# A change to a kernel

A Trainium2 kernel in raw Bass. Each change is traced through the code before it is run; then its result is given, and at the end why.

## The inputs

From the reference program:

~~~python
D_MODEL = 1024
BATCH = 1
SEQ = 512
DEPTH = 2
N_MIXERS = 4
HEAD_DIM = 64
ROPE_THETA = 10000.0
NORM_EPS = 1e-6
PLE_DIM = 256
Q_BLOCK = 128
NEG_INF = -1e30
DIFF_HEADS = D_MODEL // (2 * HEAD_DIM)
DIFF_VDIM = 2 * HEAD_DIM
DIFF_IN = 4 * DIFF_HEADS * HEAD_DIM + DIFF_HEADS * DIFF_VDIM
DIFF_OUT = DIFF_HEADS * DIFF_VDIM
DIFF_LAMBDA_STD = 0.1
NSA_HEADS = D_MODEL // HEAD_DIM
NSA_GROUPS = 4
NSA_CMP_LEN = 32
NSA_CMP_STRIDE = 16
NSA_CMP_HIDDEN = 128
NSA_SLC_BLOCK = 64
NSA_TOPN = 16
NSA_N_LOCAL = 2
NSA_WINDOW = 512
NSA_Q_CHUNK = 16
NSA_FORCE_BONUS = 1e4
NSA_IN = NSA_HEADS * HEAD_DIM + 6 * NSA_GROUPS * HEAD_DIM + 3 * NSA_HEADS
NSA_OUT = NSA_HEADS * HEAD_DIM
MOBA_HEADS = D_MODEL // HEAD_DIM
MOBA_BLOCK = 256
MOBA_TOPK = 3
MOBA_Q_CHUNK = 8
MOBA_IN = 3 * MOBA_HEADS * HEAD_DIM
MOBA_OUT = MOBA_HEADS * HEAD_DIM
DIL_PATTERNS = ((128, 1), (512, 4), (2048, 16))
DIL_HEADS = 8
DIL_Q_BLOCK = 64
DIL_IN = len(DIL_PATTERNS) * 3 * DIL_HEADS * HEAD_DIM
~~~

The reference program's inputs, by name, type and shape:

~~~text
x: float32 [1, 512, 1024]
p: float32 [2, 1, 512, 256]
positions: int32 [1, 512]
norm_gains: float32 [2, 4, 1024]
ple_norm_g: float32 [2, 1024]
ple_gate_w: float32 [2, 1024, 1024]
ple_proj_w: float32 [2, 256, 1024]
ffn_w_up: float32 [2, 1024, 5632]
ffn_conv_w: float32 [2, 3, 5632]
ffn_conv_b: float32 [2, 5632]
ffn_w_down: float32 [2, 2816, 1024]
diff_w_in: float32 [1, 1024, 3072]
diff_w_out: float32 [1, 1024, 1024]
diff_lam_q1: float32 [1, 64]
diff_lam_k1: float32 [1, 64]
diff_lam_q2: float32 [1, 64]
diff_lam_k2: float32 [1, 64]
diff_subln_g: float32 [1, 128]
nsa_w_in: float32 [1, 1024, 2608]
nsa_w_out: float32 [1, 1024, 1024]
nsa_ck_pos: float32 [1, 32, 64]
nsa_ck_w1: float32 [1, 32, 64, 128]
nsa_ck_w2: float32 [1, 128, 64]
nsa_cv_pos: float32 [1, 32, 64]
nsa_cv_w1: float32 [1, 32, 64, 128]
nsa_cv_w2: float32 [1, 128, 64]
moba_w_in: float32 [0, 1024, 3072]
moba_w_out: float32 [0, 1024, 1024]
dil_w_in: float32 [0, 1024, 4608]
dil_w_out: float32 [0, 512, 1024]
~~~

## The kernel

This version passes the check below. Parts that the changes do not touch are left out, as marked.

~~~python
from contextlib import ExitStack, contextmanager
import math
import numpy as np
import concourse.bass as bass
import concourse.mybir as mybir
F32 = mybir.dt.float32
F32R = mybir.dt.float32r
BF16 = mybir.dt.bfloat16
I32 = mybir.dt.int32
ALU = mybir.AluOpType
ACT = mybir.ActivationFunctionType
AX = mybir.AxisListType
P = 128
SEQ = 512
D = 1024
TT = SEQ // P
KT = D // P
HEAD = 64
HALF = D // 2
# ... lines 20 to 27 left out
GROUPS = 4
GHEADS = D // HEAD // GROUPS
ORDER = (0, 3, 1, 2)
DEEP = 3
CMP_LEN = 32
CMP_STRIDE = 16
N_CMP = (SEQ - CMP_LEN) // CMP_STRIDE + 1
N_PAD = 32
# ... lines 36 to 41 left out
PARTS = 4
# ... lines 43 to 59 left out
class Chain:
    def __init__(self, engine, sem):
        self.engine, self.sem, self.base, self.n = engine, sem, 0, 0
    def step(self, ins):
        ins.then_inc(self.sem, 1)
        self.n += 1
# ... lines 66 to 68 left out
    def wait(self, last):
        self.engine.wait_ge(self.sem, self.base + self.n - last)
    @contextmanager
    def loop(self, start, end, per):
        before = self.base + self.n
# ... lines 74 to 78 left out
def trunk(nc, x_in, w_in, const_in, gain_in, conv_in, subln_in, lam_in, pos_in, pT_in, w1_in,
          cpos_in, w2_in, out):
    ctx = ExitStack()
    with ctx:
# ... lines 83 to 85 left out
        nT_hi = sb("nT_hi", [P, KT, SEQ], F32R)
        nT_lo = sb("nT_lo", [P, KT, SEQ], F32R)
# ... lines 88 to 90 left out
        cosT = sb("cosT", [P, SEQ])
        sinT = sb("sinT", [P, SEQ])
# ... lines 93 to 107 left out
        y0 = sb("y0", [P, TT, HALF])
        nm = sb("nm", [P, TT, 2])
# ... lines 110 to 114 left out
        cst = sb("cst", [P, 3, TT * GHEADS])
        def overlay(*parts):
            with ExitStack() as on:
                return [sb(*part, on=on) for part in parts]
        const, pos_i, ang, turn, xn0, red, lam_v, lam_p = overlay(
            ("const", [P, C_ALL], F32), ("pos_i", [P, SEQ], I32), ("ang", [P, SEQ], F32),
            ("turn", [P, SEQ], F32), ("xn0", [P, TT, D], F32), ("red", [P, SEQ], F32), ("lam_v", [P, 4, HEAD], F32), ("lam_p", [P, 2, HEAD], F32))
        (V, oT0_hi, oT0_lo, qT0, qT1, kT0, kT1, sh, t1, pr, amix, pT, o_raw, o_nrm, o_sq) = overlay(
            ("V", [P, TT, D], F32), ("oT0_hi", [P, KT, SEQ], F32R), ("oT0_lo", [P, KT, SEQ], F32R),
            ("qT0", [P, SEQ], F32), ("qT1", [P, SEQ], F32), ("kT0", [P, SEQ], F32), ("kT1", [P, SEQ], F32),
            ("sh", [P, SEQ], F32), ("t1", [P, SEQ], F32),
            ("pr", [P, 2, SEQ], F32), ("amix", [P, 2, SEQ], F32), ("pT", [P, 2, SEQ], F32),
            ("o_raw", [P, TT, P], F32), ("o_nrm", [P, TT, P], F32), ("o_sq", [P, TT, P], F32))
        qT, kT = [qT0, qT1], [kT0, kT1]
        hT_hi, hT_lo = overlay(("hT_hi", [P, FT, SEQ], F32R), ("hT_lo", [P, FT, SEQ], F32R))
        room = ("xn", [P, D], F32)
        xn, pe_raw, pe_hi, pe_lo, sg = overlay(
# ... lines 132 to 156 stand in the diff
        A, B = [banks_a[:, n, :] for n in range(4)], [banks_b[:, n, :] for n in range(4)]
        names = """
        x_in0 x_in1 x_in2 x_in3 consts_in gain_in gpost_in conv_in lamv_in pos_in sub_in
        w_in0 w_in1 w_in2 w_in3 w_hi_done w_lo_done units_done tile_done
        consts_ready rope_in rope_tab lam_sum lam_exp lam_ready
        std_done xn_done xT_done nhi_done nlo_done x_updated
        ysq_done y0_done ystd_done xfirst_done v_done
        qrope_done krope_done scores_done negmax_done probs_done mix_done mixT_done ovar_done orinv_done pT_done pv_done
# ... lines 165 to 174 stand in the diff
        S = {n: ctx.enter_context(nc.semaphore(n)) for n in names}
        block = ctx.enter_context(nc.Block())
        def tok(t):
# ... lines 178 to 183 stand in the diff
            if q == 0:
                return ((A[0], A[1]), (A[2], A[3]), (B[0], B[1]), (B[2], B[3]))[t]
            return (B[2], B[3]) if t == TT - 1 else (B[0], B[1])
        def normed(q, t):
            return xn0[:, t, :] if q == 0 else xn[:, :]
        @block.sync
        def _(sp):
# ... lines 191 to 194 left out
            with sp.Fori(1, UNITS // RAW) as i:
                for r in range(RAW):
                    sp.wait_ge(S["w_lo_done"], i * (PARTS * RAW) + PARTS * (r + 1 - RAW))
                    sp.dma_start(w_raw[r][:, :], w_in[bass.ds(i * RAW + r, 1), :, :].rearrange("a p n -> (a p) n"))\
# ... lines 199 to 207 left out
        def _(pool):
            chain = Chain(pool, S["chain_pool"])
            link = chain.link
            for n, c in enumerate((-0.5, 1.5)):
                link(pool.memset(coef[:, n, :], c))
            def low(k, slot, u1, parts=range(PARTS)):
                pool.wait_ge(S["w_hi_done"], u1)
                for part in parts:
                    cols = slice(part * D // PARTS, (part + 1) * D // PARTS)
                    pool.tensor_tensor(w_lo[slot][:, cols], w_raw[k % RAW][:, cols], w_hi[slot][:, cols].bitcast(F32),
                                       ALU.subtract).then_inc(S["w_lo_done"], 1)
# ... lines 219 to 225 left out
            def o_normed(h):
# ... lines 227 to 229 left out
                for n in range(NEWTON):
                    link(pool.tensor_tensor(e, y, y, ALU.mult))
                    link(pool.tensor_tensor(e, e, v, ALU.mult))
                    link(pool.tensor_tensor(e, e, coef[:, 1, :], ALU.add))
                    last = pool.tensor_tensor(y, y, e, ALU.mult)
                    if n < NEWTON - 1:
                        link(last)
                last.then_inc(S["orinv_done"], 1)
# ... lines 238 to 253 left out
            def weigh(g, n):
                m, c, k = sequence[n]
                qt = ORDER[k]
                width = (qt + 1) * P
                pool.wait_ge(S["gstat_done"], 16 * g + n + 1)
                for j in range(2):
                    cols = gp[:, n % DEEP, j, 0:width]
                    gate = gates[:, qt, bass.ds(12 * g + (3 * (2 * m + j) + 1 + c), 1)]
                    pool.tensor_scalar(cols, cols, grec[:, n % 4, j:j + 1], gate, ALU.mult, ALU.mult)\
                        .then_inc(S["gnorm_done"], 1)
# ... lines 264 to 274 left out
        def _(act):
            chain = Chain(act, S["chain_act"])
            link = chain.link
            def signal(ins, name, value):
                ins.then_inc(S[name], 1)
                act.wait_ge(S[name], value)
            def w_high(u, i=0, per=0):
# ... lines 282 to 286 left out
                act.activation(w_hi[u % RING][:, :], w_raw[u % RAW][:, :], ACT.Copy).then_inc(S["w_hi_done"], 1)
# ... lines 288 to 357 left out
            def mlp(layer, name):
                U = PLAN[name]
                def pair(i, p, peeled):
# ... lines 361 to 462 left out
            def exps(h, p, qt):
                for c in range(2):
# ... lines 465 to 469 left out
                    signal(act.activation((scores, pr[:, qt % 2, 0:n])[c], scores, ACT.Exp,
                                          bias=nm[:, qt, c:c + 1],
                                          accum_out=sums[:, p, qt, c:c + 1]),
# ... lines 473 to 490 left out
            def head(h, p, first=False, keys=True, queries=True, i=0, per=0, u=0):
# ... lines 492 to 502 left out
                if not first:
# ... lines 504 to 511 left out
            head(0, 0, first=True, u=UH + 3)
            with chain.loop(0, (DIFF_HEADS - 4) // 2, 2) as i:
# ... lines 514 to 528 left out
            for dst, src in ((w1k[:, :, :], w1_in[0, :, :, :]), (w1v[:, :, :], w1_in[1, :, :, :]), (w2[:, :, :], w2_in),
                             (KR[:, :, GROUPS, :], cpos_in[0, :, :, :]), (VR[:, :, GROUPS, :], cpos_in[1, :, :, :])):
                act.dma_start(dst, src).then_inc(S["cmpw_in"], 16)
            gains(4, None)
            for g in range(GROUPS):
                w_high(PLAN["cmp"] + RING + g)
                for odd in range(2):
                    act.activation(VR[side(odd), :, g, :], by_token(A[g][HEAD:P, :], odd), ACT.Copy)\
                        .then_inc(S["shifted_done"], 1)
            w_high(PLAN["cmp"] + RING + GROUPS)
            act.wait_ge(S["units_done"], PLAN["branch"] + 1)
            signal(act.activation(gT[:, :], B[2], ACT.Sigmoid), "gsig_done", 1)
            act.wait_ge(S["pad_ready"], 1)
            for n, (kv, dst) in enumerate(((1, hid_v), (0, hid_k))):
                act.wait_ge(S["hid_done"], n + 1)
                link(act.activation(cbias[:, kv:kv + 1], A[kv][:, GROUPS * N_CMP:GROUPS * N_CMP + 1], ACT.Copy))
                signal(act.activation(dst[:, :, 0:N_CMP], A[kv][:, 0:GROUPS * N_CMP].rearrange("p (g n) -> p g n", g=GROUPS),
                                      ACT.Gelu_apprx_tanh, bias=cbias[:, kv:kv + 1]), "gelc_done", n + 1)
            act.wait_ge(S["gatesT_done"], 1)
            link(act.activation(gates[:, :, :], A[3].rearrange("p (t n) -> p t n", t=TT)[:, :, 0:3 * D // HEAD],
                                ACT.Copy))
            act.wait_ge(S["kv_done"], 2)
            for m in range(2):
                chain.step(act.activation(kcmp[side(m), :, :], A[2][0:HEAD, 0:P].rearrange("p (g n) -> p g n", g=GROUPS),
                                          ACT.Copy))
# ... lines 554 to 588 stand in the diff
                        signal(act.activation(Q[2 * n + m][side(m), :], B[n][side(m), :], ACT.Copy), "ghi_done",
# ... lines 590 to 596 stand in the diff
                w_high(u + 2, i, per)
                act.wait_ge(S["groupkv_done"], 3 * g + 3)
                for c in range(2):
                    signal(act.activation(Kh[side(c), c, :], B[2][side(c), :], ACT.Copy), "ghi_done", 8 * g + 4 + c + 1)
                for c in range(2):
                    signal(act.activation(Kh[side(1 - c), c, :], Kh[side(c), c, :].bitcast(F32), ACT.Copy), "ghi_done",
                           8 * g + 6 + c + 1)
                act.wait_ge(S["glo_done"], 6 * g + 6)
                for c in range(2):
                    signal(act.activation(Kl[side(1 - c), c, :], Kl[side(c), c, :].bitcast(F32), ACT.Copy), "gkx_done",
# ... lines 607 to 637 stand in the diff
            output_norm(3, 4, "down1", FT, 5)
            embed(1, None, 5)
        @block.vector
        def _(dve):
            chain = Chain(dve, S["chain_dve"])
            link = chain.link
            def signal(ins, name, value):
                ins.then_inc(S[name], 1)
                dve.wait_ge(S[name], value)
            def prepare(q, t):
                if t == 0:
                    dve.wait_ge(S["gain_in"], 16 * (q + 1))
                elif q:
# ... lines 651 to 653 left out
                for half in range(2):
                    cols = slice(HALF * half, HALF * half + HALF)
                    dve.scalar_tensor_tensor(normed(q, t)[:, cols], x[:, t, cols], rinv[:, t:t + 1], g_pre[:, cols],
                                             ALU.mult, ALU.mult).then_inc(S["xn_done"], 1)
            def nT_low(q, t):
                for b, bank in enumerate(xT_banks(q, t)):
                    dve.wait_ge(S["nhi_done"], 8 * q + 2 * t + b + 1)
                    signal(dve.tensor_tensor(nT_lo[:, 4 * b:4 * b + 4, tok(t)],
                                             bank.rearrange("p (k n) -> p k n", k=4),
                                             nT_hi[:, 4 * b:4 * b + 4, tok(t)].bitcast(F32), ALU.subtract),
                           "nlo_done", 8 * q + 2 * t + b + 1)
            def output_norm(r, phase, name, n, q):
                U = PLAN[name]
                dve.wait_ge(S["gpost_in"], 16 * (r + 1))
                for t in range(TT):
                    dve.wait_ge(S["ysq_done"], 4 * r + t + 1)
                    signal(dve.tensor_tensor(y0[:, t, :], B[t], g_post[:, 0:HALF], ALU.mult), "y0_done", 4 * r + t + 1)
                def update(t):
# ... lines 672 to 674 left out
                    dve.scalar_tensor_tensor(x[:, t, 0:HALF], y0[:, t, :], scale, x[:, t, 0:HALF], ALU.mult, ALU.add)\
                        .then_inc(S["xfirst_done"], 1)
                    link(dve.scalar_tensor_tensor(A[t], A[t], scale, g_post[:, HALF:D], ALU.mult, ALU.mult))
                    signal(dve.tensor_tensor(x[:, t, HALF:D], x[:, t, HALF:D], A[t], ALU.add), "x_updated",
# ... lines 679 to 697 left out
            def mlp(layer, name):
                def pair(i, p):
                    j = 2 * i + p
                    def taps(v, dst, bank):
# ... lines 702 to 705 left out
                        last = dve.scalar_tensor_tensor(dst[:, 2:SEQ], bank[:, 0:SEQ - 2], conv[:, bass.ds(4 * f, 1)],
# ... lines 707 to 783 left out
            def maxima(qt, b, scores, negmax, step):
                n = (qt + 1) * P
                dve.wait_ge(S[scores], 2 * step + 2)
# ... lines 787 to 800 left out
            def o_variance(h, p):
# ... lines 802 to 809 left out
                signal(dve.tensor_scalar(y, y, -1.0, float(0x5F3759DF), ALU.mult, ALU.add), "ovar_done", h + 1)
            def oT_low(h):
                dve.wait_ge(S["oThi_done"], h + 1)
                signal(dve.scalar_tensor_tensor(
                    oT0_lo[:, bass.ds(h, 1), :].rearrange("p a n -> p (a n)"), A[2][:, :], subg[:, :],
                    oT0_hi[:, bass.ds(h, 1), :].rearrange("p a n -> p (a n)").bitcast(F32), ALU.mult, ALU.subtract),
# ... lines 816 to 820 left out
            def head(h, p, first=False, keys=True, queries=True):
# ... lines 822 to 825 left out
                if not first:
# ... lines 827 to 833 left out
                if not first:
# ... lines 835 to 840 left out
            head(0, 0, first=True)
            with chain.loop(0, (DIFF_HEADS - 4) // 2, 2 * (12 + 3 + 3 + 5)) as i:
# ... lines 843 to 852 left out
            for g in range(GROUPS):
                dve.wait_ge(S["units_done"], PLAN["cmp"] + g + 1)
                bank = A[g][0:HEAD, :]
                link(dve.tensor_tensor(kt1[:, :], bank, sinT[0:HEAD, :], ALU.mult))
                chain.step(dve.tensor_tensor(bank, bank, cosT[0:HEAD, :], ALU.mult))
                link(dve.stream_shuffle(ksh[:, :], kt1[:, :], [(n + 16) % 32 for n in range(32)]))
                for odd in range(2):
# ... lines 860 to 873 stand in the diff
                U = PLAN["group"]
                flat = "p t h n -> p (t h) n"
                def over_heads(mask):
# ... lines 877 to 886 stand in the diff
                    signal(dve.reciprocal(grec[:, n % 4, :], grec[:, n % 4, :]), "gstat_done", 16 * g + n + 1)
# ... lines 888 to 895 stand in the diff
                            signal(dve.tensor_tensor(Q[2 * n + m][side(1 - m), :], B[n][side(m), :],
                                                     Q[2 * n + m][side(m), :].bitcast(F32), ALU.subtract), "glo_done",
                                   6 * g + 2 * n + m + 1)
                    if n == 1 and first:
                        dve.wait_ge(S["kchi_done"], 1)
                        dve.tensor_tensor(kc[:, :, 1, :], kcmp[:, :, :], kc[:, :, 0, :].bitcast(F32), ALU.subtract)\
                            .then_inc(S["kclo_done"], 1)
                        dve.wait_ge(S["cm_in"], 16)
                        link(dve.tensor_scalar(cm[:, 1, :], cm[:, 0, :], -MASKED, MASKED, ALU.mult, ALU.add))
                for c in range(2):
                    dve.wait_ge(S["ghi_done"], 8 * g + 4 + c + 1)
                    dve.tensor_tensor(Kl[side(c), c, :], B[2][side(c), :], Kh[side(c), c, :].bitcast(F32),
                                      ALU.subtract).then_inc(S["glo_done"], 1)
                dve.wait_ge(S["csc_done"], g + 1)
                for m in range(2):
                    ts_ = slice(2 * m, 2 * m + 2)
                    both = A[m].rearrange("p (t h b n) -> p t h b n", t=2, h=GHEADS, b=2)
                    for b, other in ((1, over_heads(cm[:, 1, :])[:, ts_]), (0, sc[:, ts_, :, :])):
                        link(dve.tensor_tensor(sc[:, ts_, :, :], both[:, :, :, b, :], other, ALU.add))
                link(dve.tensor_reduce(cst[:, 0, :], sc[:, :, :, :].rearrange(flat), AX.X, ALU.max))
                signal(dve.tensor_tensor(sc[:, :, :, :].rearrange(flat), sc[:, :, :, :].rearrange(flat),
                                         cst[:, 0, :].unsqueeze(2).broadcast_to([P, TT * GHEADS, N_PAD]), ALU.subtract),
                       "cexp_in", g + 1)
                gmaxima(0)
                dve.wait_ge(S["cexp_done"], g + 1)
                signal(dve.tensor_tensor(pc[:, :, :, :], pc[:, :, :, :], over_heads(cm[:, 0, :]), ALU.mult),
                       "cm_done", g + 1)
                link(dve.tensor_reduce(cst[:, 1, :], pc[:, :, :, :].rearrange(flat), AX.X, ALU.add))
                link(dve.tensor_scalar(cst[:, 1, :], cst[:, 1, :], 1e-30, None, ALU.max))
                link(dve.reciprocal(cst[:, 2, :], cst[:, 1, :]))
                of_heads = cst[:, 2, :].rearrange("p (t h) -> p t h", t=TT)
                link(dve.tensor_tensor(
                    of_heads, of_heads,
                    gates[:, :, bass.ds(12 * g, 12)].rearrange("p t (h b) -> p t h b", b=3)[:, :, :, 0], ALU.mult))
# ... lines 930 to 951 stand in the diff
            embed(1, None, 5)
        @block.tensor
        def _(pe):
            def weights(u):
                pe.wait_ge(S["w_lo_done"], u * PARTS)
            def transpose(dst, src):
                return pe.matmul(dst, src, ident[:, :], start=True, stop=True, is_transpose=True)
            def transposes(q, t):
                if q and t < TT - 1:
                    pe.wait_ge(S["nlo_done"], 8 * q + 2 * t)
                for b, bank in enumerate(xT_banks(q, t)):
                    pe.wait_ge(S["xn_done"], 8 * q + 2 * t + b + 1)
                    for k in range(4):
                        m = transpose(bank[:, k * P:(k + 1) * P], normed(q, t)[:, (4 * b + k) * P:(4 * b + k + 1) * P])
                    m.then_inc(S["xT_done"], 1)
            def features(bank, slot, rhs_hi, rhs_lo, part=None, cols=slice(0, SEQ), passes=None):
# ... lines 968 to 972 left out
                for k, pas in steps:
                    w = (w_hi, w_hi, w_lo)[pas][slot]
                    r = (rhs_hi, rhs_lo, rhs_hi)[pas]
                    m = pe.matmul(bank[:, cols], w[:, k * P:(k + 1) * P], r[:, k, cols], start=(k, pas) == (0, 0),
                                  stop=(k, pas) == (KT - 1, 2))
                return m
            def tokens(bank, slot, c, lhs_hi, lhs_lo, kk, t, n_k, passes=range(3)):
                for pas in passes:
                    w = (w_hi, w_lo, w_hi)[pas][slot]
                    a = (lhs_hi, lhs_hi, lhs_lo)[pas]
                    m = pe.matmul(bank[:, :], a[:, kk, tok(t)], w[:, c * HALF:(c + 1) * HALF],
# ... lines 984 to 997 left out
            def by_tile(U, units, banks, lhs_hi, lhs_lo, n_k, within, at, free=None):
# ... lines 999 to 1029 left out
            def feature_part(U):
                return lambda n, m, passes: features(A[n], (U + n) % RING, nT_hi, nT_lo,
                                                     cols=slice(256 * m, 256 * m + 256), passes=passes)
# ... lines 1033 to 1103 left out
            def scores(h, p, qt):
# ... lines 1105 to 1107 left out
                for c in range(2):
                    rows = slice(HEAD * c, HEAD * c + HEAD)
# ... lines 1110 to 1172 left out
            head(0, 0, first=True)
# ... lines 1174 to 1190 left out
            features(B[2], U % RING, nT_hi, nT_lo).then_inc(S["units_done"], 1)
            pe.wait_ge(S["shifted_done"], 2 * GROUPS)
            pe.wait_ge(S["cmpw_in"], 80)
            for kv, w1, Z in ((1, w1v, VR), (0, w1k, KR)):
                pe.wait_ge(S["kr_done"], 4 if kv else 2 * GROUPS)
                for m in range(CMP_LEN // 2):
                    at = m // (CMP_STRIDE // 2)
                    ins = pe.matmul(A[kv][:, 0:(GROUPS + 1) * N_CMP], w1[:, m, :],
                                    Z[:, m % (CMP_STRIDE // 2), :, at:at + N_CMP],
                                    start=m == 0, stop=m == CMP_LEN // 2 - 1)
                ins.then_inc(S["hid_done"], 1)
            pe.wait_ge(S["gsig_done"], 1)
            pe.wait_ge(S["pad_ready"], 1)
            for t in range(TT):
                m = transpose(A[3][:, tok(t)], gT[:, tok(t)])
            m.then_inc(S["gatesT_done"], 1)
            def compressed_kv():
                pe.wait_ge(S["gelc_done"], 2)
                pe.matmul(A[2][0:HEAD, 0:P], w2[:, 0, :], hid_k[:, :, :].rearrange("p g n -> p (g n)"), start=True,
                          stop=True).then_inc(S["kv_done"], 1)
                for g in range(GROUPS):
                    m = pe.matmul(A[2][0:N_PAD, P + HEAD * g:P + HEAD * g + HEAD], hid_v[:, g, :], w2[:, 1, :],
                                  start=True, stop=True)
                m.then_inc(S["kv_done"], 1)
            def group(g, first):
# ... lines 1216 to 1225 stand in the diff
                            m = pe.matmul(A[t // 2][:, n * 2 * N_PAD:(n + 1) * 2 * N_PAD], Q[h][:, tok(t)],
                                          kc[:, bass.ds(g, 1), :, :].rearrange("p a b n -> p (a b n)"), start=True,
                                          stop=True)
                    m.then_inc(S["csc_done"], 1)
                def cturn():
                    pe.wait_ge(S["cp_done"], g + 1)
                    for t in range(TT):
                        m = transpose(A[3][:, tok(t)], pc[:, t, :, :].rearrange("p h n -> p (h n)"))
                    m.then_inc(S["cpT_done"], 1)
                def vturn():
                    pe.wait_ge(S["vT_done"], g + 1)
                    for t in range(TT):
# ... lines 1238 to 1247 stand in the diff
                    width = (qt + 1) * P
                    if n == 0:
                        pe.wait_ge(S["ghi_done"], 8 * g + 8)
                        pe.wait_ge(S["gkx_done"], 2 * g + 2)
                    elif n > 1:
                        pe.wait_ge(S["gprobs_done"], 32 * g + 2 * (n - 1))
                    for j in range(2):
                        for K in (Kh, Kl):
                            pe.matmul(B[2 * (n % 2) + j][:, 0:width], Q[2 * m + j][:, tok(qt)], K[:, c, 0:width],
                                      start=K is Kh, stop=False)
# ... lines 1258 to 1284 stand in the diff
                    weights(4 * g + (U + n + 1))
                    features(B[n], (U + n) % RING, nT_hi, nT_lo).then_inc(S["units_done"], 1)
                    if n == 0 and first:
                        compressed_kv()
                    if n == 2:
                        compressed_scores()
                weights(4 * g + (U + 4))
                for part in range(2):
                    features(A[2], (U + 3) % RING, nT_hi, nT_lo, part)
                gscores(0)
                features(A[2], (U + 3) % RING, nT_hi, nT_lo, 2).then_inc(S["units_done"], 1)
# ... lines 1296 to 1311 stand in the diff
                if n == 3:
                    pe.wait_ge(S["goTlo_done"], 2 * GROUPS)
            output(PLAN["out1"], 8, 4, oT1_hi, oT1_lo, KT, 2, last_pairs)
            mlp(1, "up1", 4)
            down(1, "down1", 5, 3)
            embed(1, None, 5)
# ... lines 1318 to 1323 left out
def rotary(w):
    k, n = w.shape
    return w.reshape(k, n // HEAD, 2, 2, 16).transpose(0, 1, 3, 2, 4).reshape(k, n)
def pack(i):
    H = 2 * DIFF_HEADS * HEAD
# ... lines 1329 to 1333 left out
    kv = GROUPS * HEAD
    at = D + kv * np.arange(7)
    part = {n: nw[:, at[j]:at[j + 1]] for j, n in enumerate(("kc", "vc", "ks", "vs", "kw", "vw"))}
    for n in ("kc", "ks", "kw"):
        part[n] = rotary(part[n])
    pair = lambda a, b, g: np.concatenate([part[a][:, g * HEAD:(g + 1) * HEAD], part[b][:, g * HEAD:(g + 1) * HEAD]], 1)
    for layer in range(LAYERS):
        if layer == 1:
            units += [by_features(pair("kc", "vc", g)) for g in range(GROUPS)]
            wide = np.zeros((D, P), np.float32)
            wide[:, :3 * D // HEAD] = nw[:, at[6]:]
            units.append(by_features(wide))
            nq = by_features(rotary(nw[:, :D]))
            for g in range(GROUPS):
                units += [nq[2 * g:2 * g + 2], by_features(pair("ks", "kw", g)), by_features(pair("vs", "vw", g))]
# ... lines 1349 to 1355 left out
def constants():
    c = np.zeros((P, C_ALL), np.float32)
    row = np.arange(P) % HEAD
    freq = 16 * (row // 32) + row % 16
    c[:, C_INV] = np.float32(THETA) ** (-(2 * freq).astype(np.float32) / np.float32(HEAD))
# ... lines 1361 to 1364 left out
    last = np.arange(N_PAD) * CMP_STRIDE + CMP_LEN - 1
# ... lines 1366 to 1402 left out
~~~

## The check

Each version is built for the chip and then run in the instruction-level simulator with its race detector on. The run must end, and the outputs must be finite and agree with the reference within bounds. A version can fail by a data race, a semaphore race, a deadlock, NaN or inf, wrong values, a read of memory that it has not written, or a refusal by the build. The simulator fills memory that was never written with NaN and refuses most reads of bytes that still belong to an earlier tile.

## Change 1, to the kernel above

~~~diff
--- before.py
+++ after.py
@@ -132,25 +132,29 @@
             room, ("pe_raw", [P, 2, SEQ], F32), ("pe_hi", [P, 2, SEQ], F32R), ("pe_lo", [P, 2, SEQ], F32R),
             ("sg", [P, TT, HALF], F32))
         keep1 = [("oT1_hi", [P, KT, SEQ], F32R), ("oT1_lo", [P, KT, SEQ], F32R),
-                 ("kcmp", [P, GROUPS, N_PAD], F32), ("kc", [P, GROUPS, 2, N_PAD], F32R), ("Vblk", [P, GROUPS, GHEADS * HEAD], F32),
+                 ("kcmp", [P, GROUPS, N_PAD], F32), ("kc", [P, GROUPS, 2, N_PAD], F32R), ("Vc", [P, GROUPS, 2 * HEAD], F32R),
                  ("gates", [P, TT, 3 * D // HEAD], F32)]
-        (_, oT1_hi, oT1_lo, kcmp, kc, Vblk, gates, w1k, w1v, KR, VR, hid_k, hid_v, w2, cbias, gT, ksh, kt1) = overlay(
+        (_, oT1_hi, oT1_lo, kcmp, kc, Vc, gates, w1k, w1v, KR, VR, hid_k, hid_v, w2, cbias, gT, ksh, kt1) = overlay(
             ("room_cmp", *room[1:]), *keep1, ("w1k", [P, CMP_LEN // 2, CMP_HIDDEN], F32), ("w1v", [P, CMP_LEN // 2, CMP_HIDDEN], F32),
             ("KR", [P, CMP_STRIDE // 2, GROUPS + 1, N_PAD], F32), ("VR", [P, CMP_STRIDE // 2, GROUPS + 1, N_PAD], F32),
             ("hid_k", [P, GROUPS, N_PAD], F32), ("hid_v", [P, GROUPS, N_PAD], F32),
             ("w2", [P, 2, HEAD], F32), ("cbias", [P, 2], F32), ("gT", [P, SEQ], F32),
             ("ksh", [HEAD, SEQ], F32), ("kt1", [HEAD, SEQ], F32))
-        (_, _, _, _, _, _, _, cm, Vg, Kh, Kl, Q0, Q1, Q2, Q3, gp, gpT, sc, pc, pcT, gsum, grec) = overlay(
+        (_, _, _, _, _, _, _, cm, Vs, Kh, Kl, Q0, Q1, Q2, Q3, gp, gpT_hi, gpT_lo, pcT_hi, pcT_lo, gsum, grec) = overlay(
             ("room_group", *room[1:]), *[("again_" + n, s, d) for n, s, d in keep1],
-            ("cm", [P, 2, TT * N_PAD], F32), ("Vg", [P, TT, P], F32),
+            ("cm", [P, 2, TT * N_PAD], F32), ("Vs", [P, TT, 2, 2 * HEAD], F32R),
             ("Kh", [P, 2, SEQ], F32R), ("Kl", [P, 2, SEQ], F32R),
             ("Q0", [P, SEQ], F32R), ("Q1", [P, SEQ], F32R), ("Q2", [P, SEQ], F32R), ("Q3", [P, SEQ], F32R),
-            ("gp", [P, DEEP, 2, SEQ], F32), ("gpT", [P, 2, 2, SEQ], F32),
-            ("sc", [P, TT, GHEADS, N_PAD], F32), ("pc", [P, TT, GHEADS, N_PAD], F32),
-            ("pcT", [P, TT, P], F32), ("gsum", [P, 4, 2], F32), ("grec", [P, 4, 2], F32))
+            ("gp", [P, DEEP, 2, SEQ], F32), ("gpT_hi", [P, DEEP, SEQ], F32R), ("gpT_lo", [P, DEEP, SEQ], F32R),
+            ("pcT_hi", [P, SEQ], F32R), ("pcT_lo", [P, SEQ], F32R), ("gsum", [P, 4, 2], F32), ("grec", [P, 4, 2], F32))
         Q = [Q0, Q1, Q2, Q3]
-        vT = y0[:, 0, :]
+        vT, oT = y0[:, 0, :], y0[:, 1, :]
+        sc, pc = [y0[:, n, :].rearrange("p (t h n) -> p t h n", t=TT, h=GHEADS) for n in (2, 3)]
         sequence = [(m, c, k) for m in range(2) for c in range(2) for k in range(TT)]
+        chunks = [(n, kb, min(2, ORDER[k] + 1 - kb)) for n, (m, c, k) in enumerate(sequence)
+                  for kb in range(0, ORDER[k] + 1, 2)]
+        CHUNKS = len(chunks)
+        chunks_of = [[i for i in range(CHUNKS) if chunks[i][0] == n] for n in range(len(sequence))]
         gsh, gt1 = xn[:, 0:SEQ], xn[:, SEQ:2 * SEQ]
         banks_a = ctx.enter_context(nc.psum_tensor("banks_a", [P, 4, 512], F32))
         banks_b = ctx.enter_context(nc.psum_tensor("banks_b", [P, 4, 512], F32))
@@ -165,10 +169,10 @@
         oraw_done onrm_done oT_done oThi_done oTlo_done
         aff_done gateconv_done conv_done gelu_done h_done hhi_done hlo_done
         ple_in pehi_done pelo_done sig_done xhalf_done
-        cmpw_in kr_done shifted_done gsig_done gatesT_done hid_done gelc_done kv_done kvc_done kchi_done kclo_done pad_ready cm_in
-        groupkv_done ghi_done glo_done gkx_done vT_done vTt_done vg_done
-        csc_done cexp_in cexp_done cm_done cp_done cpT_done cpTc_done
-        gscores_done gnegmax_done gprobs_done gstat_done gnorm_done gT_done gpTa_done gpTv_done gpv_done
+        cmpw_in kr_done shifted_done gsig_done gatesT_done hid_done gelc_done kv_done kvc_done vclo_done kchi_done kclo_done pad_ready cm_in
+        groupkv_done ghi_done glo_done gkx_done vT_done vTt_done vshi_done vslo_done
+        csc_done cexp_in cexp_done cm_done cp_done cpT_done cpThi_done cpTlo_done
+        gscores_done gnegmax_done gprobs_done gstat_done gnorm_done gT_done gpThi_done gpTlo_done gpv_done gspill_done gfold_done
         goThi_done goTlo_done
         out_done chain_act chain_dve chain_pool
         """.split()
@@ -178,6 +182,10 @@
             return slice(t * P, (t + 1) * P)
         def side(m):
             return slice(m * HEAD, (m + 1) * HEAD)
+        def of_half(cols):
+            return cols.rearrange("p (b t q) -> p b t q", b=2, t=2)
+        def of_head(rows, j):
+            return banks_a[rows, 0:2, :].rearrange("p b (t j q) -> p j b t q", t=2, j=2)[:, j]
         def by_token(cols, odd):
             return cols.rearrange("p (n j o) -> p o j n", j=CMP_STRIDE // 2, o=2)[:, odd, :, :]
         def xT_banks(q, t):
@@ -554,35 +562,43 @@
             chain.wait(0)
             signal(act.activation(kc[:, :, 0, :], kcmp[:, :, :], ACT.Copy), "kchi_done", 1)
             for h in range(GHEADS):
-                signal(act.activation(Vblk[32 * h:32 * h + 32, :, HEAD * h:HEAD * h + HEAD],
+                signal(act.activation(Vc[N_PAD * h:N_PAD * h + N_PAD, :, 0:HEAD],
                                       A[2][0:N_PAD, P:P + GROUPS * HEAD].rearrange("p (g n) -> p g n", g=GROUPS),
                                       ACT.Copy), "kvc_done", h + 1)
+            act.wait_ge(S["vclo_done"], 1)
+            for h in range(1, GHEADS):
+                signal(act.activation(Vc[N_PAD * h:N_PAD * h + N_PAD, :, HEAD:2 * HEAD],
+                                      Vc[0:N_PAD, :, HEAD:2 * HEAD].bitcast(F32), ACT.Copy), "kvc_done", GHEADS + h)
             act.dma_start(cm[:, 0, :], const_in[:, C_CMP:C_ALL]).then_inc(S["cm_in"], 16)
-            def goT_high(pair, m):
-                act.wait_ge(S["gpv_done"], 8 * pair + 8)
-                signal(act.activation(oT1_hi[:, bass.ds(pair, 1), :].rearrange("p a n -> p (a n)"),
-                                      A[m], ACT.Copy), "goThi_done", pair + 1)
+            def spill(pair):
+                act.wait_ge(S["gpv_done"], (CHUNKS // 2) * pair + CHUNKS // 2)
+                for j in range(2):
+                    signal(act.activation(of_half(oT[side(j), :]), of_head(side(1), j), ACT.Copy), "gspill_done",
+                           2 * pair + j + 1)
+            def goT_high(pair):
+                act.wait_ge(S["gfold_done"], 2 * pair + 2)
+                signal(act.activation(oT1_hi[:, bass.ds(pair, 1), :].rearrange("p a n -> p (a n)"), oT, ACT.Copy),
+                       "goThi_done", pair + 1)
             def group(g, first, i=0, u=0, per=0):
-                def gexps(n):
+                def gexps(n, j):
                     m, c, k = sequence[n]
                     qt = ORDER[k]
                     width = (qt + 1) * P
-                    for j in range(2):
-                        act.wait_ge(S["gnegmax_done"], 16 * g + n + 1)
-                        if n >= DEEP:
-                            act.wait_ge(S["gT_done"], 32 * g + 2 * (n - DEEP + 1))
-                        elif not first:
-                            act.wait_ge(S["gT_done"], 32 * g)
-                        signal(act.activation(gp[:, n % DEEP, j, 0:width], B[2 * (n % 2) + j][:, 0:width], ACT.Exp,
-                                              bias=nm[:, qt, j:j + 1], accum_out=gsum[:, n % 4, j:j + 1]),
-                               "gprobs_done", 32 * g + (2 * n + j + 1))
-                def gp_turned(n):
-                    width = (ORDER[sequence[n][2]] + 1) * P
-                    act.wait_ge(S["gT_done"], 32 * g + (2 * n + 1))
-                    if not (first and n < 2):
-                        act.wait_ge(S["gpv_done"], 16 * g + (n - 1))
-                    signal(act.activation(gpT[:, n % 2, 0, 0:width], A[2][:, 0:width], ACT.Copy), "gpTa_done",
-                           16 * g + n + 1)
+                    act.wait_ge(S["gnegmax_done"], 16 * g + n + 1)
+                    if n >= DEEP:
+                        act.wait_ge(S["gT_done"], CHUNKS * g + (chunks_of[n - DEEP][-1] + 1))
+                    elif not first:
+                        act.wait_ge(S["gT_done"], CHUNKS * g)
+                    signal(act.activation(gp[:, n % DEEP, j, 0:width], B[2 * (n % 2) + j][:, 0:width], ACT.Exp,
+                                          bias=nm[:, qt, j:j + 1], accum_out=gsum[:, n % 4, j:j + 1]),
+                           "gprobs_done", 32 * g + (2 * n + j + 1))
+                def gpT_high(i):
+                    width = 2 * P * chunks[i][2]
+                    act.wait_ge(S["gT_done"], CHUNKS * g + (i + 1))
+                    if not (first and i < DEEP):
+                        act.wait_ge(S["gpv_done"], CHUNKS * g + (i + 1 - DEEP))
+                    signal(act.activation(gpT_hi[:, i % DEEP, 0:width], A[2 + i % 2][:, 0:width], ACT.Copy),
+                           "gpThi_done", CHUNKS * g + (i + 1))
                 def query_high(n):
                     act.wait_ge(S["groupkv_done"], 3 * g + 1 + n)
                     for m in range(2):
@@ -590,7 +606,7 @@
                                8 * g + 2 * n + m + 1)
                 w_high(u, i, per)
                 if not first:
-                    goT_high(2 * g - 1, 1)
+                    goT_high(2 * g - 1)
                 query_high(0)
                 w_high(u + 1, i, per)
                 query_high(1)
@@ -607,31 +623,36 @@
                            2 * g + c + 1)
                 act.wait_ge(S["cexp_in"], g + 1)
                 signal(act.activation(pc[:, :, :, :], sc[:, :, :, :], ACT.Exp), "cexp_done", g + 1)
-                gexps(0)
+                for j in range(2):
+                    gexps(0, j)
                 act.wait_ge(S["units_done"], PLAN["group"] + 4 * g + 4)
                 signal(act.activation(vT, A[2], ACT.Copy), "vT_done", g + 1)
-                gexps(1)
                 act.wait_ge(S["cpT_done"], g + 1)
-                signal(act.activation(pcT[:, :, :], A[3].rearrange("p (t n) -> p t n", t=TT), ACT.Copy),
-                       "cpTc_done", g + 1)
+                signal(act.activation(pcT_hi[:, :], A[3], ACT.Copy), "cpThi_done", g + 1)
                 act.wait_ge(S["vTt_done"], g + 1)
-                signal(act.activation(Vg[:, :, :], A[2].rearrange("p (t n) -> p t n", t=TT), ACT.Copy),
-                       "vg_done", g + 1)
-                gexps(2)
+                signal(act.activation(Vs[:, :, :, 0:HEAD], A[2].rearrange("p (t c d) -> p t c d", t=TT, c=2), ACT.Copy),
+                       "vshi_done", g + 1)
+                for j in range(2):
+                    gexps(1, j)
                 for n in range(len(sequence)):
-                    gp_turned(n)
-                    if n + DEEP < len(sequence):
-                        gexps(n + DEEP)
+                    for j in range(2):
+                        if j < len(chunks_of[n]):
+                            gpT_high(chunks_of[n][j])
+                        if n + 2 < len(sequence):
+                            gexps(n + 2, j)
+                        if j == 0 and n == 9:
+                            spill(2 * g)
                     if n == 1:
                         w_high(u + 3, i, per)
-                    if n == 9:
-                        goT_high(2 * g, 0)
+                    if n == 10:
+                        goT_high(2 * g)
+                spill(2 * g + 1)
             UG = PLAN["group"] + RING
             group(0, True, u=UG)
             with chain.loop(1, GROUPS, 0) as g:
                 group(g, False, i=g, u=UG, per=4)
             w_high(PLAN["out1"] + RING)
-            goT_high(2 * GROUPS - 1, 1)
+            goT_high(2 * GROUPS - 1)
             output_norm(2, 3, "out1", 8, 4, asked=1)
             gains(5, 3)
             mlp(1, "up1")
@@ -860,14 +881,17 @@
                     signal(dve.tensor_tensor(KR[side(odd), :, g, :], by_token(bank, odd), by_token(ksh[:, :], odd),
                                              ALU.subtract), "kr_done", 2 * g + odd + 1)
                 if g == 0:
-                    for pad in (hid_k[:, :, N_CMP:N_PAD], hid_v[:, :, N_CMP:N_PAD]):
-                        chain.step(dve.memset(pad, 0.0))
+                    chain.step(dve.memset(hid_k[:, :, N_CMP:N_PAD], 0.0))
                     chain.wait(0)
-                    signal(dve.memset(Vblk[:, :, :], 0.0), "pad_ready", 1)
-            def goT_low(pair, m):
+                    signal(dve.memset(hid_v[:, :, N_CMP:N_PAD], 0.0), "pad_ready", 1)
+            def fold(pair):
+                for j in range(2):
+                    dve.wait_ge(S["gspill_done"], 2 * pair + j + 1)
+                    dve.tensor_tensor(of_half(oT[side(j), :]), of_head(side(0), j), of_half(oT[side(j), :]), ALU.add)                        .then_inc(S["gfold_done"], 1)
+            def goT_low(pair):
                 dve.wait_ge(S["goThi_done"], pair + 1)
                 signal(dve.tensor_tensor(
-                    oT1_lo[:, bass.ds(pair, 1), :].rearrange("p a n -> p (a n)"), A[m],
+                    oT1_lo[:, bass.ds(pair, 1), :].rearrange("p a n -> p (a n)"), oT,
                     oT1_hi[:, bass.ds(pair, 1), :].rearrange("p a n -> p (a n)").bitcast(F32), ALU.subtract),
                     "goTlo_done", pair + 1)
             def group(g, first):
@@ -877,10 +901,12 @@
                     return mask.rearrange("p (t n) -> p t n", t=TT).unsqueeze(2).broadcast_to([P, TT, GHEADS, N_PAD])
                 def gmaxima(n):
                     maxima(ORDER[sequence[n][2]], 2 * (n % 2), "gscores_done", "gnegmax_done", 16 * g + n)
-                def gp_turned(n):
-                    width = (ORDER[sequence[n][2]] + 1) * P
-                    dve.wait_ge(S["gT_done"], 32 * g + (2 * n + 2))
-                    signal(dve.tensor_copy(gpT[:, n % 2, 1, 0:width], A[3][:, 0:width]), "gpTv_done", 16 * g + n + 1)
+                def gpT_low(i):
+                    width = 2 * P * chunks[i][2]
+                    dve.wait_ge(S["gpThi_done"], CHUNKS * g + (i + 1))
+                    signal(dve.tensor_tensor(gpT_lo[:, i % DEEP, 0:width], A[2 + i % 2][:, 0:width],
+                                             gpT_hi[:, i % DEEP, 0:width].bitcast(F32), ALU.subtract), "gpTlo_done",
+                           CHUNKS * g + (i + 1))
                 def inverse_sums(n):
                     dve.wait_ge(S["gprobs_done"], 32 * g + (2 * n + 2))
                     link(dve.tensor_scalar(grec[:, n % 4, :], gsum[:, n % 4, :], 1e-30, None, ALU.max))
@@ -888,8 +914,13 @@
                 for n in range(3):
                     dve.wait_ge(S["units_done"], U + 4 * g + (n + 1))
                     rope_in_bank(B[n], B[n], "groupkv_done", 3 * g + n + 1, (gt1, gsh), (SCALE, SCALE, 1.0)[n])
+                    if n == 0 and first:
+                        dve.wait_ge(S["kvc_done"], 1)
+                        signal(dve.tensor_tensor(Vc[0:N_PAD, :, HEAD:2 * HEAD],
+                                                 A[2][0:N_PAD, P:P + GROUPS * HEAD].rearrange("p (g n) -> p g n", g=GROUPS),
+                                                 Vc[0:N_PAD, :, 0:HEAD].bitcast(F32), ALU.subtract), "vclo_done", 1)
                     if n == 0 and not first:
-                        goT_low(2 * g - 1, 1)
+                        goT_low(2 * g - 1)
                     if n < 2:
                         for m in range(2):
                             dve.wait_ge(S["ghi_done"], 8 * g + 2 * n + m + 1)
@@ -930,22 +961,33 @@
                 signal(dve.tensor_tensor(pc[:, :, :, :].rearrange(flat), pc[:, :, :, :].rearrange(flat),
                                          cst[:, 2, :].unsqueeze(2).broadcast_to([P, TT * GHEADS, N_PAD]), ALU.mult),
                        "cp_done", g + 1)
+                dve.wait_ge(S["cpThi_done"], g + 1)
+                signal(dve.tensor_tensor(pcT_lo[:, :], A[3], pcT_hi[:, :].bitcast(F32), ALU.subtract), "cpTlo_done", g + 1)
+                dve.wait_ge(S["vshi_done"], g + 1)
+                signal(dve.tensor_tensor(Vs[:, :, :, HEAD:2 * HEAD], A[2].rearrange("p (t c d) -> p t c d", t=TT, c=2),
+                                         Vs[:, :, :, 0:HEAD].bitcast(F32), ALU.subtract), "vslo_done", g + 1)
+                gmaxima(1)
                 inverse_sums(0)
-                gmaxima(1)
+                gmaxima(2)
                 inverse_sums(1)
-                gmaxima(2)
                 for n in range(len(sequence)):
-                    gp_turned(n)
-                    if n + DEEP - 1 < len(sequence):
-                        inverse_sums(n + DEEP - 1)
-                    if n + DEEP < len(sequence):
-                        gmaxima(n + DEEP)
-                    if n == 9:
-                        goT_low(2 * g, 0)
+                    for j in range(2):
+                        if j < len(chunks_of[n]):
+                            gpT_low(chunks_of[n][j])
+                        if j == 0:
+                            if n == 9:
+                                fold(2 * g)
+                            if n + DEEP < len(sequence):
+                                gmaxima(n + DEEP)
+                    if n + 2 < len(sequence):
+                        inverse_sums(n + 2)
+                    if n == 11:
+                        goT_low(2 * g)
+                fold(2 * g + 1)
             group(0, True)
             with chain.loop(1, GROUPS, 3 * 3 + 4 + 1 + 3 + 1 + 4 * TT) as g:
                 group(g, False)
-            goT_low(2 * GROUPS - 1, 1)
+            goT_low(2 * GROUPS - 1)
             output_norm(2, 3, "out1", 8, 4)
             mlp(1, "up1")
             output_norm(3, 4, "down1", FT, 5)
@@ -1216,10 +1258,10 @@
                 def compressed_scores():
                     pe.wait_ge(S["glo_done"], 6 * g + 4)
                     if first:
-                        pe.wait_ge(S["kvc_done"], GHEADS)
+                        pe.wait_ge(S["kvc_done"], 2 * GHEADS - 1)
                         pe.wait_ge(S["kclo_done"], 1)
                     else:
-                        pe.wait_ge(S["goTlo_done"], 2 * g)
+                        pe.wait_ge(S["gfold_done"], 4 * g)
                     for t in range(TT):
                         for h in range(GHEADS):
                             n = (t % 2) * GHEADS + h
@@ -1238,10 +1280,16 @@
                         m = transpose(A[2][:, tok(t)], vT[:, tok(t)])
                     m.then_inc(S["vTt_done"], 1)
                 def cvalues(m):
-                    pe.wait_ge(S["cpTc_done"], g + 1)
-                    pe.matmul(A[m], Vblk[:, bass.ds(g, 1), 2 * HEAD * m:2 * HEAD * m + 2 * HEAD]
-                              .rearrange("p a n -> p (a n)"), pcT[:, :, :].rearrange("p t n -> p (t n)"), start=True,
-                              stop=False)
+                    pe.wait_ge(S["cpTlo_done"], g + 1)
+                    if m:
+                        pe.wait_ge(S["gfold_done"], 4 * g + 2)
+                    for t in range(2):
+                        bank = A[t].rearrange("p (t j q) -> p j t q", t=2, j=2)
+                        cols = slice(2 * P * t, 2 * P * t + 2 * P)
+                        for j in range(2):
+                            rows = slice(N_PAD * (2 * m + j), N_PAD * (2 * m + j) + N_PAD)
+                            pe.matmul(bank[:, j], Vc[rows, g, :], pcT_hi[rows, cols], start=True, stop=False)
+                            pe.matmul(bank[0:HEAD, j], Vc[rows, g, 0:HEAD], pcT_lo[rows, cols], start=False, stop=False)
                 def gscores(n):
                     m, c, k = sequence[n]
                     qt = ORDER[k]
@@ -1258,27 +1306,32 @@
                     for j in range(2):
                         pe.matmul(B[2 * (n % 2) + j][:, width - P:width], ident_b[:, :], causal_b[:, :], start=False,
                                   stop=True).then_inc(S["gscores_done"], 1)
-                def gturn(n):
-                    pe.wait_ge(S["gnorm_done"], 32 * g + 2 * n + 2)
-                    if n:
-                        pe.wait_ge(S["gpTa_done"], 16 * g + n)
-                        pe.wait_ge(S["gpTv_done"], 16 * g + n)
+                def gturn(i):
+                    n, kb0, kbs = chunks[i]
+                    if kb0 == 0:
+                        pe.wait_ge(S["gnorm_done"], 32 * g + 2 * n + 2)
+                    if i >= 2:
+                        pe.wait_ge(S["gpTlo_done"], CHUNKS * g + (i - 1))
                     else:
-                        pe.wait_ge(S["vg_done"], g + 1)
-                    for j in range(2):
-                        for kb in range(ORDER[sequence[n][2]] + 1):
-                            m = transpose(A[2 + j][:, kb * P:(kb + 1) * P], gp[:, n % DEEP, j, kb * P:(kb + 1) * P])
-                        m.then_inc(S["gT_done"], 1)
-                def gvalues(n):
+                        pe.wait_ge(S[("vslo_done", "cpTlo_done")[i]], g + 1)
+                    for kb in range(kbs):
+                        for j in range(2):
+                            m = transpose(A[2 + i % 2][:, (2 * kb + j) * P:(2 * kb + j + 1) * P],
+                                          gp[:, n % DEEP, j, (kb0 + kb) * P:(kb0 + kb + 1) * P])
+                    m.then_inc(S["gT_done"], 1)
+                def gvalues(i):
+                    n, kb0, kbs = chunks[i]
                     m, c, k = sequence[n]
                     qt = ORDER[k]
-                    pe.wait_ge(S["gpTa_done"], 16 * g + n + 1)
-                    pe.wait_ge(S["gpTv_done"], 16 * g + n + 1)
-                    for kb in range(qt + 1):
-                        for j in range(2):
-                            ins = pe.matmul(A[m][side(j), tok(qt)], Vg[:, kb, side(c)],
-                                            gpT[:, n % 2, j, kb * P:(kb + 1) * P], start=False,
-                                            stop=c == 1 and k == TT - 1 and kb == qt)
+                    pe.wait_ge(S["gpTlo_done"], CHUNKS * g + (i + 1))
+                    cols = slice(2 * P * (qt % 2), 2 * P * (qt % 2) + 2 * P)
+                    for kb in range(kbs):
+                        at = slice(2 * P * kb, 2 * P * kb + 2 * P)
+                        last = c == 1 and kb0 + kb == qt
+                        pe.matmul(A[qt // 2][:, cols], Vs[:, kb0 + kb, c, :], gpT_hi[:, i % DEEP, at], start=False,
+                                  stop=last)
+                        ins = pe.matmul(A[qt // 2][0:HEAD, cols], Vs[:, kb0 + kb, c, 0:HEAD], gpT_lo[:, i % DEEP, at],
+                                        start=False, stop=last)
                     ins.then_inc(S["gpv_done"], 1)
                 U = PLAN["group"]
                 for n in range(3):
@@ -1296,16 +1349,17 @@
                 gscores(1)
                 cturn()
                 vturn()
-                cvalues(0)
-                cvalues(1)
                 gscores(2)
-                for n in range(len(sequence)):
-                    gturn(n)
-                    if n + DEEP < len(sequence):
-                        gscores(n + DEEP)
-                    if n:
-                        gvalues(n - 1)
-                gvalues(len(sequence) - 1)
+                for i in range(CHUNKS + 2):
+                    if i < CHUNKS:
+                        gturn(i)
+                        n = chunks[i][0]
+                        if i == chunks_of[n][-1] and n + DEEP < len(sequence):
+                            gscores(n + DEEP)
+                    if i in (2, 2 + CHUNKS // 2):
+                        cvalues(i // 12)
+                    if i >= 2:
+                        gvalues(i - 2)
             for g in range(GROUPS):
                 group(g, g == 0)
             def last_pairs(n):
~~~

### Trace

1. Hunks in order.
- Overlays: `Vblk` becomes `Vc` (F32R, [P,4,128]); `Vg` becomes `Vs`; `gpT` becomes `gpT_hi/lo` with 3 slots; `pcT_hi/lo`; `sc`, `pc`, `oT` move into `y0` rows 2, 3, 1; `chunks` added.
- Semaphores: `vclo_done`, `vshi/vslo_done`, `cpThi/cpTlo_done`, `gpThi/gpTlo_done`, `gspill_done`, `gfold_done`.
- `of_half`, `of_head`: views of `oT` and of banks A[0], A[1].
- ACT: `Vc` copies, `kvc_done` to 7, `spill`, `goT_high` from `oT`, `gexps(n, j)`, `gpT_high`.
- DVE: `Vblk` memset gone, `fold`, `gpT_low`, low parts of `Vc`, `pcT`, `Vs`; loop reordered.
- PE: new waits in `compressed_scores`; `cvalues`, `gturn`, `gvalues` rewritten; loop over `CHUNKS + 2`.

2. Chunks. `ORDER = (0, 3, 1, 2)` gives 1, 2, 1, 2 chunks per k, 6 per (m, c), `CHUNKS` = 24. `chunks_of`: n=0 [0], 1 [1,2], 2 [3], 3 [4,5], 8 [12], 9 [13,14], 15 [22,23]. m=0 covers chunks 0 to 11, so `spill(pair)` waits `gpv_done` 12·pair+12, the end of that pair. `i in (2, 14)` gives `i // 12` = 0 and 1, each just ahead of `gvalues(0)` and `gvalues(12)`. The counts agree.

3. Space. Group overlay in floats per partition, after the shared head: before, Vg 512 + gpT 2048 + sc, pc, pcT 1536 = 4096; after, Vs 1024 + gpT 3072 + pcT 1024 = 5120. `Vc` saves 512 against `Vblk`. Net growth is 2 KiB, and the other tensors are left out, so no total is formed.

4. `Vc` handshake. ACT writes the high half for h = 0..3 (`kvc_done` 1..4), then waits `vclo_done`. DVE makes it after `rope_in_bank` for n=0 (`units_done` U+1) and `kvc_done` 1. PE reaches `compressed_kv()` after `features(B[0])`, so both arrive. Does PE need ACT's later `w_high` first? `features(B[0])` comes ahead of `kv_done`, which ACT waits on earlier, so no cycle forms. The three copies give `kvc_done` 5..7, and `2 * GHEADS - 1` = 7. The DVE read of A[2] follows ACT's h=0 copy only, while ACT's h = 1..3 copies read `A[2][0:N_PAD, ...]`, the same bank and quadrant. The Trainium skill, PSUM — Partial Sum Buffer, states that two engines reading one bank and quadrant at once collide. `dve.wait_ge(S["kvc_done"], 1)` does not separate them. This is a possible bank conflict that depends on the schedule.

5. `y0` reuse. `sc`, `pc`, `oT` are views of a tensor outside the overlays; `sc` is first written by the `b = 1` add, `pc` by the Exp, `oT` by `spill`. `spill(2g+1)` overwrites `oT` after `goT_low(2g)` has read it? ACT's `spill(2g+1)` follows `gpv_done` 24g+24, which follows `gpTlo_done` for chunk 23, issued on DVE after `goT_low(2g)` at n = 11, whose `signal` waits for its completion. That chain closes it.

6. Deadlock around the pair change. PE at i=14 runs `gturn(14)`, then `cvalues(1)` waits `gfold_done` 4g+2. DVE runs `fold` at n=9, j=0, after `gpT_low(13)`, which needs `gturn(13)`, already issued. ACT runs `spill` after `gpT_high(13)` and `gexps(11, 0)`; `gpv_done` 12 comes from `gvalues(11)` at i=13. `gexps(11)` needs `gmaxima(11)` (DVE n=8), which needs `gscores(11)` at i=12, and `gT_done` 13. All precede i=14, so the chain resolves. For the last trips, `gvalues(23)` at i=25 feeds `spill(2g+1)` and `fold(2g+1)`, giving `gfold_done` 4g+4, the value `compressed_scores` of group g+1 waits for.

7. Transposed slots. `gturn(i)` writes A[2 + i%2] after `gpTlo_done` i−1, the read of chunk i−2. `gpT_high(i)` waits `gpv_done` i−2, the end of `gvalues(i−3)`, the last reader of slot i%3; `gpT_low` inherits it through `gpThi_done`. Chunks 0 and 1 wait `vslo_done` and `cpTlo_done`, the last readers of A[2] and A[3].

8. `cvalues` indices. `Vc[rows, g, :]` indexes with plain `g`; PE uses `for g in range(GROUPS)`, a Python integer, which is legal. Operands start at partition 32·(2m+j): 0, 32 for m=0 and 64, 96 for m=1, equal for both operands. K = 32, so each j is its own row tile.

9. Row tiles. For each t, j=0 writes `bank[:, 0]` from row tile (2m) and j=1 writes `bank[:, 1]` of the same bank A[t], all 128 partitions, from row tile (2m+1). No semaphore sits between the four matmuls. The Trainium skill, PSUM — Partial Sum Buffer, states that different row tiles cannot write one bank at the same time, that software has to synchronise them, and that it raises the collision error at four or more columns. The Trainium skill, TensorE: Matmul & The Clock Gate, states that matmuls in distinct row groups run concurrently, so program order does not keep them apart. The old `cvalues` was one full K=128 matmul per bank. This conflict is present on every schedule, first at g=0, i=2, between the `pcT_lo` matmul of j=0 (rows 0 to 31) and the `pcT_hi` matmul of j=1 (rows 32 to 63).

10. Written-bits. In bank A[t], j=0 issues `start=True` and sets bits on columns 0–127 and 256–383. j=1 then issues `start=True` with 128 output partitions, clearing the bits of the whole bank on all four quadrants. Its own two matmuls set only columns 128–255 and 384–511. `gvalues(0)` (qt=0) writes `A[0][:, 0:256]` with `start=False`: on columns 0–127 (head j=0) the bit is clear, so it overwrites the compressed-branch result instead of adding. The same occurs for every qt and both m. On a chip, heads with j=0 lose the compressed term; values stay finite but wrong.

11. Layout of the rest. `gturn` places (kb, j) at column (2kb+j)·128, so `at` holds j=0 then j=1, matching the (t, j, q) layout of `of_head`. Partitions 0–63 hold hi·hi + hi·lo, partitions 64–127 lo·hi; `spill` copies the upper half and `fold` adds the lower after `gspill_done` 2·pair+j+1. `fold` j=0 reads partitions 0–63 while `spill` j=1 reads 64–127, different quadrants. The shapes match at [64,2,2,128].

12. Weighing. Two faults hold on every schedule: the unsynchronised row-tile writes into one bank (step 9) and the cleared bits (step 10). The first is met inside `cvalues(0)` of group 0, ahead of the overwrite in `gvalues(0)` and well ahead of the output comparison. The read overlap of step 4 is earlier, only possible, and of the same class. Whether the race detector or the builder reports the row-tile case, the Trainium skill does not say. The forecast is a PSUM bank conflict, with wrong values next.

Verdict before the run: it fails with a data race (chance of passing: 3 in 100).

### Result

The version failed with a data race.

~~~text
PsumBankConflict: PSUM bank conflict (core 0): DVE READ(banks_a) and the earlier Activation READ(banks_a) both use PSUM bank 2, partitions 0-31, and nothing orders them: the earlier instruction is Activation instruction #500 and engine DVE is only synchronized with Activation instructions through #498.
Prior Instruction I-1991 : ACT Activation wait:S[kvc_done]>=2 out=[dt.float32r@Vc_set+32768:[[512, 32], [128, 4], [1, 64]]] in=[dt.float32@banks_a_set+1152:[[2048, 32], [1, 256]], 0, 1, 0] func=ActivationFunctionType.Copy  update:S[kvc_done]++1
Current Instruction I-4659 : DVE TensorTensor wait:S[kvc_done]>=1 out=[dt.float32r@Vc_set+64:[[512, 32], [128, 4], [1, 64]]] in=[dt.float32@banks_a_set+1152:[[2048, 32], [1, 256]], dt.float32@Vc_set:[[512, 32], [128, 4], [1, 64]]] op=AluOpType.subtract  update:S[vclo_done]++1
~~~

## Why change 1 failed

Another version passed the same check. Against the failing version (the hunks that bear on the fault; 3 others are left out):

~~~diff
--- before.py
+++ after.py
@@ -915,7 +915,7 @@
                     dve.wait_ge(S["units_done"], U + 4 * g + (n + 1))
                     rope_in_bank(B[n], B[n], "groupkv_done", 3 * g + n + 1, (gt1, gsh), (SCALE, SCALE, 1.0)[n])
                     if n == 0 and first:
-                        dve.wait_ge(S["kvc_done"], 1)
+                        dve.wait_ge(S["kvc_done"], GHEADS)
                         signal(dve.tensor_tensor(Vc[0:N_PAD, :, HEAD:2 * HEAD],
                                                  A[2][0:N_PAD, P:P + GROUPS * HEAD].rearrange("p (g n) -> p g n", g=GROUPS),
                                                  Vc[0:N_PAD, :, 0:HEAD].bitcast(F32), ALU.subtract), "vclo_done", 1)
~~~

ACT copies `A[2][0:N_PAD, P:P + GROUPS * HEAD]` into `Vc` four times, for h = 0 to 3, raising `kvc_done` to 1, 2, 3, 4. DVE's new subtract for the low half of `Vc` reads the same PSUM slice behind `dve.wait_ge(S["kvc_done"], 1)`, which orders it after the h = 0 copy alone.

The message names the pair. I-4659 is that subtract (`wait:S[kvc_done]>=1`, updating `vclo_done`). I-1991 waits on `kvc_done>=2` and writes at `Vc_set+32768`, which is 64 rows of 512 elements, so it is the h = 2 copy. DVE is synchronised through #498, the h = 0 copy, and this copy is #500. Both read bank 2, partitions 0-31, at offset 1152 = 2·512 + 128.

The rule is the one cited in step 4, and the message agrees with it: two engines on one bank and quadrant collide even when both only read. On a chip, an overlap would raise `PSUM_COLLISION` and mostly return wrong data (not run).

The repair `dve.wait_ge(S["kvc_done"], GHEADS)` waits for all four copies. This cures the fault, since the later copies (`kvc_done` 5 to 7) read `Vc` in SBUF. The four ACT reads also stood in the earlier kernel, where the printed DVE code had no such subtract. The trace's two `cvalues` faults were never reached in this run.

The trace in hindsight. Step 4 found the reported pair, but step 12 rested the forecast on another cause, the row-tile writes of step 9, ranking step 4 lower as "only possible". The pair is unordered on every schedule, the detector reports missing order, and the pair stands earlier in the program than `cvalues(0)`, so it came first.

Step 4 is false in saying that the conflict "depends on the schedule", and step 12 in calling it "only possible": whether the reads overlap in time may vary, but the missing order, which the check reports, does not.

Steps 9 and 10 stay unsettled: whether the checker reports them is not run, and the passing version's `cvalues` is outside the listed hunk. Step 6 leaned on the left-out body of `maxima`, step 4 on that of `w_high`.

To carry over. When a change adds a second engine's read of a PSUM bank and quadrant that another engine reads several times, check that the wait value covers the last of those reads, not only the one whose output is needed. Such a pair with no ordering is a fault on every schedule for a race detector and ranks by its place in the program.
